# A change to a kernel

A Trainium2 kernel in Tile. Each change is traced through the code before it is run; then its result is given, and at the end why.

## The inputs

From the reference program:

~~~python
D_MODEL = 1024
BATCH = 1
SEQ = 1024
DEPTH = 1
MIX_WIDTH = D_MODEL
GLA_HEADS = 4
GLA_DV = MIX_WIDTH // 2 // GLA_HEADS
GLA_DK = GLA_DV // 2
GLA_GATE_RANK = 16
GLA_GATE_NORM = 16.0
GLA_CHUNK = 64
SWA_HEAD_DIM = 64
SWA_Q_HEADS = MIX_WIDTH // 2 // SWA_HEAD_DIM
SWA_KV_HEADS = 2
SWA_BLOCK = 128
SWA_WINDOW = 128
REL_BUCKETS = 32
REL_MAX_DIST = 128
D_FF = 4 * D_MODEL
NORM_EPS = 1e-6
COL_SIZES = (
    GLA_HEADS * GLA_DK,
    GLA_HEADS * GLA_DK,
    GLA_HEADS * GLA_DV,
    GLA_HEADS * GLA_DV,
    2 * GLA_GATE_RANK,
    SWA_Q_HEADS * SWA_HEAD_DIM,
    SWA_KV_HEADS * SWA_HEAD_DIM,
    SWA_KV_HEADS * SWA_HEAD_DIM,
)
IN_COLS = int(sum(COL_SIZES))
SPLITS = [int(s) for s in np.cumsum(COL_SIZES)[:-1]]
kernel_name = "hybrid_gla_swa_bidir_encoder_layer"
_drawn_inputs = setup_inputs
def setup_inputs(seed: int = 0) -> dict:
    key = jax.random.key(seed)
    ks = jax.random.split(key, 20)
    nrm = lambda k, shape, scale: jax.random.normal(k, shape, jnp.float32) * scale
    gain = lambda k, shape: 1.0 + nrm(k, shape, 0.02)
    gla_w = GLA_HEADS * GLA_DK
    return {
        "x": nrm(ks[0], (BATCH, SEQ, D_MODEL), 1.0),
        "norm_mix_pre": gain(ks[1], (DEPTH, D_MODEL)),
        "w_in": nrm(ks[2], (DEPTH, D_MODEL, IN_COLS), D_MODEL ** -0.5),
        "w_gate_up_fwd": nrm(ks[3], (DEPTH, GLA_GATE_RANK, gla_w), GLA_GATE_RANK ** -0.5),
        "b_gate_fwd": nrm(ks[4], (DEPTH, gla_w), 0.1),
        "w_gate_up_bwd": nrm(ks[5], (DEPTH, GLA_GATE_RANK, gla_w), GLA_GATE_RANK ** -0.5),
        "b_gate_bwd": nrm(ks[6], (DEPTH, gla_w), 0.1),
        "gla_norm": gain(ks[7], (DEPTH, GLA_DV)),
        "swa_sink": nrm(ks[8], (DEPTH, SWA_Q_HEADS), 0.5),
        "rel_bias": nrm(ks[9], (REL_BUCKETS, SWA_Q_HEADS), 0.5),
        "w_out": nrm(ks[10], (DEPTH, MIX_WIDTH, D_MODEL), MIX_WIDTH ** -0.5),
        "norm_mix_post": gain(ks[11], (DEPTH, D_MODEL)),
        "norm_mlp_pre": gain(ks[12], (DEPTH, D_MODEL)),
        "w_up": nrm(ks[13], (DEPTH, D_MODEL, D_FF), D_MODEL ** -0.5),
        "w_down": nrm(ks[14], (DEPTH, D_FF, D_MODEL), D_FF ** -0.5),
        "norm_mlp_post": gain(ks[15], (DEPTH, D_MODEL)),
    }
def setup_inputs(seed=0):
    import zlib
    import numpy as np
    out = dict(_drawn_inputs(seed))
    spreads = {}
    factors = {'gla_norm': 3.692,
     'swa_sink': 64.0,
     'norm_mix_post': 3.788,
     'norm_mlp_pre': 13.79,
     'norm_mlp_post': 17.699}
    for name, (base, spread) in spreads.items():
        noise = np.random.default_rng([zlib.crc32(name.encode()), seed]).standard_normal(out[name].shape)
        drawn = base * np.exp(spread * noise) if base else spread * noise
        out[name] = __import__('jax').numpy.asarray(drawn.astype(out[name].dtype))
    for name, factor in factors.items():
        out[name] = (out[name] * factor).astype(out[name].dtype)
    return out
~~~

## The kernel

This version passes the check below.

~~~python
import math
from contextlib import ExitStack
import numpy as np
import concourse.bass as bass
from concourse import mybir
F32 = mybir.dt.float32
F32R = mybir.dt.float32r
I32 = mybir.dt.int32
AF = mybir.ActivationFunctionType
ALU = mybir.AluOpType
D = 1024
S = 1024
NT = 8
FF = 4096
EPS = 1e-6
BIG = 1e30
C_Q, C_K, C_V, C_GA, C_Z, C_QS, C_KS, C_VS = 0, 256, 512, 1024, 1536, 1568, 2080, 2208
KB = 256
class Stop(Exception):
    pass
def hybrid_layer(tc, x, g_mix_pre, w_in, w_gu_f, b_g_f, w_gu_b, b_g_b, gla_norm, sink, rel_bias, w_out,
                 g_mix_post, g_mlp_pre, w_up, w_down, g_mlp_post, onehot, relmask, out):
    nc = tc.nc
    with ExitStack() as ctx:
        sb = ctx.enter_context(tc.tile_pool(name="sb", bufs=1))
        ps = ctx.enter_context(tc.tile_pool(name="ps", bufs=1, space=bass.MemoryType.PSUM))
        dr = ctx.enter_context(tc.tile_pool(name="dr", bufs=1, space=bass.MemoryType.DRAM))
        BUFS = {"mm": 2, "ga": 2, "tr": 2, "lg": 2}
        def bank(tag, name="bk"):
            return ps.tile([128, 512], F32, tag=tag, bufs=BUFS[tag], name=name)
        def slot(tag, kb, dt, name, bufs=1):
            t = sb.tile([128, int(kb * KB)], dt, tag=tag, bufs=bufs, name=name)
            def cut(off, n, *shape):
                ap = t[:, int(round(off * KB)):int(round(off * KB)) + n]
                if len(shape) == 2:
                    ap = ap.rearrange("p (a b) -> p a b", a=shape[0])
                return ap
            def cut3(off, a, b):
                return cut(off, a * b, a, b)
            cut.three = cut3
            return cut
        cst = slot("cst", 3.25, F32, "cst")
        ident = cst(0, 128)
        wdiag = cst(0.5, 128)
        mask_t = sb.tile([128, 128], I32, name="mask_lt")
        mask_lt = mask_t[:, :]
        so = [1.0]
        def small(n):
            ap = cst(so[0], n)
            so[0] += n / KB
            assert so[0] <= 3.25
            return ap
        gnh = small(1)
        sgn = small(2)
        mhalf = small(8)
        nsink = small(8)
        dsc = small(32).rearrange("p (h n) -> p h n", h=4)
        rings = {}
        def tiny_ring(name, n, w):
            rings[name] = [[small(w) for _ in range(n)], 0]
        tiny_ring("misc", 16, 8)
        tiny_ring("gla", 8, 4)
        tiny_ring("swa", 16, 4)
        def tiny(n=8, ring="misc"):
            r = rings[ring]
            r[1] += 1
            return r[0][r[1] % len(r[0])][:, 0:n]
        nc.scalar.preload_act_table_set("natural_log_exp_and_others")
        nc.gpsimd.memset(ident, 1.0)
        nc.gpsimd.affine_select(out=ident, in_=ident, pattern=[[1, 128]], base=0, channel_multiplier=-1,
                                compare_op=ALU.is_equal, fill=0.0)
        nc.vector.memset(mhalf, -0.5)
        nc.vector.memset(sgn[0:64, 0:1], 1.0 / 16)
        nc.vector.memset(sgn[64:128, 0:1], -1.0 / 16)
        nc.vector.memset(sgn[0:64, 1:2], -1.0 / 16)
        nc.vector.memset(sgn[64:128, 1:2], 1.0 / 16)
        def transpose4(dst_bank, srcs):
            for i, s in enumerate(srcs):
                nc.tensor.transpose(dst_bank[:, i * 128:(i + 1) * 128], s, ident)
        def rstd_of(ss, n=1):
            r = tiny(n)
            nc.gpsimd.tensor_scalar(r, ss, EPS, None, op0=ALU.add)
            nc.gpsimd.tensor_tensor(out=r, in0=r, in1=mhalf[:, 0:n], op=ALU.pow)
            return r
        def raw_tile():
            return slot("raw", 4, F32, "raw", 2)
        w_in_r = w_in[0].rearrange("(kt p) c -> p kt c", p=128)
        def split(raw, hi, lo):
            nc.scalar.copy(hi, raw)
            nc.vector.tensor_sub(lo, raw, hi)
        class Win:
            def fetch(self, cols):
                raw = raw_tile().three(0, 8, 128)
                w = 0
                for c0, n in cols:
                    nc.sync.dma_start(raw[:, :, w:w + n], w_in_r[:, :, c0:c0 + n])
                    w += n
                hi = slot("wh", 4, F32R, "wh", 2).three(0, 8, 128)
                lo = slot("wl", 4, F32R, "wl", 2).three(0, 8, 128)
                split(raw, hi, lo)
                return hi, lo
        uth = [None, None]
        utl = [None, None]
        for hf in range(2):
            uth[hf] = slot(f"U{2 * hf}", 16, F32R, "uth").three(0, 8, 512)
            utl[hf] = slot(f"U{2 * hf + 1}", 16, F32R, "utl").three(0, 8, 512)
        def dense_half(w, half):
            hi, lo = w
            p = bank("mm", "pin")
            n = 0
            for a, b in ((hi, uth[half]), (lo, uth[half]), (hi, utl[half])):
                for kt in range(8):
                    nc.tensor.matmul(p, lhsT=a[:, kt, :], rhs=b[:, kt, :], start=n == 0, stop=n == 23)
                    n += 1
            return p
        e0 = slot("G0", 16, F32, "e0")
        e1 = slot("G1", 16, F32, "e1")
        e2 = slot("G2", 20, F32, "e2")
        e3 = slot("G3", 8, F32R, "e3")
        e4 = slot("S3", 2, F32R, "e4")
        e5 = slot("S0", 16, F32, "e5")
        s2 = slot("S2", 18, F32, "s2")
        win = Win()
        seq = [("ks", [(C_KS, 128)]), ("vs", [(C_VS, 128)])]
        seq += [(f"qs{i}", [(C_QS + 64 * i, 64), (C_QS + 64 * (i + 4), 64)]) for i in range(4)]
        for hp in range(2):
            seq += [(f"k{hp}", [(C_K + 128 * hp, 128)]), (f"q{hp}", [(C_Q + 128 * hp, 128)])]
            seq += [(f"v{h}", [(C_V + 128 * h, 128)]) for h in (2 * hp, 2 * hp + 1)]
        seq += [(f"ga{h}", [(C_GA + 128 * h, 128)]) for h in range(4)]
        queue = []
        nxt = [0]
        def fetch_next():
            if nxt[0] < len(seq):
                queue.append((seq[nxt[0]][0], win.fetch(seq[nxt[0]][1])))
                nxt[0] += 1
        def dense(name):
            nm, w = queue.pop(0)
            assert nm == name, (nm, name)
            r = [dense_half(w, 0), dense_half(w, 1)]
            fetch_next()
            return r
        gb = e0(12, 1024)
        xts = [e0(4 * t, 1024) for t in range(3)] + [e5(4 * t, 1024) for t in range(4)]
        xt = []
        def load_x(t):
            xt.append(xts[t % 7])
            nc.sync.dma_start(xt[t], x[0, t * 128:(t + 1) * 128, :])
        load_x(0)
        nc.sync.dma_start(gb, g_mix_pre.broadcast_to([128, 1024]))
        load_x(1)
        zraw = raw_tile().three(0, 8, 32)
        nc.sync.dma_start(zraw, w_in_r[:, :, C_Z:C_Z + 32])
        zw = e4.three(0, 8, 64)
        nc.scalar.copy(zw[:, :, 0:32], zraw)
        nc.vector.tensor_sub(zw[:, :, 32:64], zraw, zw[:, :, 0:32])
        load_x(2)
        load_x(3)
        for t in range(NT):
            xn = e1(4 * (t % 2), 1024)
            ss = tiny(1)
            nc.scalar.activation(xn, xt[t], AF.Square, scale=1.0 / 32, accum_out=ss)
            r = rstd_of(ss)
            nc.vector.scalar_tensor_tensor(out=xn, in0=xt[t], scalar=r, in1=gb, op0=ALU.mult, op1=ALU.mult)
            for k4 in range(2):
                p = bank("tr", "pxt")
                transpose4(p, [xn[:, (k4 * 4 + j) * 128:(k4 * 4 + j + 1) * 128] for j in range(4)])
                p3 = p.rearrange("p (a b) -> p a b", a=4)
                h_ = uth[t // 4][:, k4 * 4:k4 * 4 + 4, (t % 4) * 128:(t % 4 + 1) * 128]
                l_ = utl[t // 4][:, k4 * 4:k4 * 4 + 4, (t % 4) * 128:(t % 4 + 1) * 128]
                nc.scalar.copy(h_, p3)
                nc.vector.tensor_sub(l_, p3, h_)
            if t == 0:
                for k in range(4, 7):
                    load_x(k)
                fetch_next()
                load_x(7)
            if t == 2:
                fetch_next()
        nc.gpsimd.memset(wdiag, 1.0)
        nc.gpsimd.affine_select(out=wdiag, in_=wdiag, pattern=[[1, 128]], base=0, channel_multiplier=-1,
                                compare_op=ALU.not_equal, fill=2.0)
        nc.gpsimd.memset(mask_lt, 1)
        nc.gpsimd.affine_select(out=mask_lt, in_=mask_lt, pattern=[[1, 128]], base=0, channel_multiplier=-1,
                                compare_op=ALU.is_gt, fill=0)
        nc.gpsimd.memset(dsc, 0.0)
        nc.sync.dma_start(gnh, gla_norm.rearrange("a p -> p a"))
        sk = tiny(8)
        nc.sync.dma_start(sk, sink.broadcast_to([128, 8]))
        nc.vector.tensor_scalar(nsink, sk, -1.0, None, op0=ALU.mult)
        bias = s2.three(0, 8, 384)
        oh = s2(12, 512)[0:32]
        rb = s2(14, 8)[0:32]
        rm = e2(16, 512)[0:8]
        brow = s2(15, 512)[0:8]
        nc.sync.dma_start(oh, onehot)
        nc.sync.dma_start(rb, rel_bias)
        nc.sync.dma_start(rm, relmask.broadcast_to([8, 512]))
        pb = bank("lg", "pb")
        nc.tensor.matmul(pb[0:8, :], lhsT=rb, rhs=oh, start=True, stop=True)
        nc.vector.scalar_tensor_tensor(out=brow, in0=pb[0:8, :], scalar=-1.0, in1=rm, op0=ALU.mult, op1=ALU.add)
        bscr = dr.tile([8, 128 * 512], F32, name="bscr")
        nc.sync.dma_start(bscr.rearrange("h (c j) -> h c j", c=128), brow[:, None, :].broadcast_to([8, 128, 512]))
        for h in range(8):
            src = bscr[h, 127:127 + 511 * 128].rearrange("(c j) -> c j", j=511)[:, 0:384]
            nc.sync.dma_start(bias[:, h, :], src)
        graw = e2.three(14, 4, 128)
        gw = e3.three(4, 4, 128)
        glo = e3.three(6, 4, 128)
        nc.gpsimd.memset(graw[0:96], 0.0)
        for r0 in (0, 32, 64):
            nc.sync.dma_start(graw[r0:r0 + 16, :, 0:64], w_gu_f[0].rearrange("p (h d) -> p h d", h=4))
            nc.sync.dma_start(graw[r0 + 16:r0 + 32, :, 64:128], w_gu_b[0].rearrange("p (h d) -> p h d", h=4))
        nc.sync.dma_start(graw[96:97, :, 0:64], b_g_f.rearrange("a (h d) -> a h d", h=4))
        nc.sync.dma_start(graw[96:97, :, 64:128], b_g_b.rearrange("a (h d) -> a h d", h=4))
        nc.scalar.copy(gw[0:97], graw[0:97])
        nc.vector.tensor_sub(glo[64:97], graw[64:97], gw[64:97])
        nc.scalar.copy(gw[64:96], glo[64:96])
        nc.gpsimd.dma_start(gw[97:98], glo[96:97].bitcast(F32))
        s0 = slot("S0", 16, F32R, "s0")
        s1 = slot("S1", 20, F32R, "s1")
        kkh = [s0(0, 1024), s0(4, 1024)]
        kkl = s0(8, 1024)
        vs = s1(0, 2048).rearrange("p (b k d) -> p b k d", b=8, k=2)
        def evac_ks(half):
            sl = slice(half * 512, half * 512 + 512)
            p = pk[half]
            for kv in range(2):
                for r0 in (64 * kv, 64 - 64 * kv):
                    nc.scalar.copy(kkh[kv][r0:r0 + 64, sl], p[64 * kv:64 * kv + 64, :])
                r0 = 64 * kv
                nc.vector.tensor_sub(kkl[r0:r0 + 64, sl], p[r0:r0 + 64, :], kkh[kv][r0:r0 + 64, sl])
        def evac_vs(half):
            t = e2(16 + 2 * half, 512)
            nc.scalar.copy(t, pv[half])
            p = bank("tr", "pvt")
            transpose4(p, [t[:, j * 128:(j + 1) * 128] for j in range(4)])
            p4 = p.rearrange("p (b k d) -> p b k d", b=4, k=2)
            for kv in range(2):
                hi = vs[:, half * 4:half * 4 + 4, kv, 0:64]
                nc.scalar.copy(hi, p4[:, :, kv, :])
                nc.vector.tensor_sub(vs[:, half * 4:half * 4 + 4, kv, 64:128], p4[:, :, kv, :], hi)
        zf = e1(8, 1024)[0:32]
        zst = e3(0, 1024)
        one = tiny(1)
        ones = e1(8, 1024)[96:98]
        nc.vector.memset(ones, 1.0)
        nc.scalar.copy(zst[96:98], ones)
        def z_half(half):
            sl = slice(half * 512, half * 512 + 512)
            p = bank("mm", "pz")
            for kt in range(8):
                nc.tensor.matmul(p[0:64, :], lhsT=zw[:, kt, :], rhs=uth[half][:, kt, :], start=kt == 0, stop=kt == 7)
                if kt < 7:
                    nc.tensor.matmul(p[0:32, :], lhsT=zw[:, kt, 0:32], rhs=utl[half][:, kt, :], start=False, stop=False)
                if kt == 0:
                    nc.tensor.matmul(p[0:32, :], lhsT=zw[:, 7, 0:32], rhs=utl[half][:, 7, :], start=False, stop=False)
            nc.scalar.copy(zf[:, sl], p[32:64, :])
            nc.vector.tensor_add(zf[:, sl], p[0:32, :], zf[:, sl])
            nc.scalar.copy(zst[0:32, sl], zf[:, sl])
            nc.vector.tensor_sub(zst[32:64, sl], zf[:, sl], zst[0:32, sl])
            nc.scalar.copy(zst[64:96, sl], zf[:, sl])
        wks, wvs = queue.pop(0)[1], queue.pop(0)[1]
        pk, pv = [None, None], [None, None]
        for half in range(2):
            z_half(half)
            pk[half] = dense_half(wks, half)
            if half:
                fetch_next()
            pv[half] = dense_half(wvs, half)
            evac_ks(half)
            evac_vs(half)
        fetch_next()
        scm = e2(12.5, 264)
        scm3 = scm.rearrange("p (c j) -> p c j", j=66)
        nc.vector.memset(scm, 1.0)
        nc.vector.memset(scm3[:, :, 0:1], 0.0)
        LA2 = e2(4, 1056)
        LA = LA2.rearrange("p (c j) -> p c j", j=66)
        W2 = e2(8.25, 1056)
        W = W2.rearrange("p (c j) -> p c j", j=66)
        nc.gpsimd.memset(LA2, 0.0)
        xd = [dr.tile([128, 1024], F32, name=f"xd{h}") for h in range(4)]
        for h in range(4):
            L = e2(16 * (h % 2), 1024)
            gs = []
            for half in range(2):
                g = bank("ga", "pg")
                nc.tensor.matmul(g, lhsT=gw[0:98, h, :], rhs=zst[0:98, half * 512:half * 512 + 512],
                                 start=True, stop=True)
                nc.scalar.activation(L[:, half * 512:half * 512 + 512], g, AF.Abs)
                gs.append(g)
            nc.scalar.activation(L, L, AF.Exp, scale=-1.0)
            nc.scalar.activation(L, L, AF.Ln, bias=1.0)
            L3 = L.rearrange("p (c j) -> p c j", j=64)
            for half in range(2):
                g3 = gs[half].rearrange("p (c j) -> p c j", j=64)
                cs = slice(half * 8, half * 8 + 8)
                for r0, o0 in ((0, 1), (64, 2)):
                    nc.vector.scalar_tensor_tensor(out=LA[r0:r0 + 64, cs, o0:o0 + 64], in0=g3[r0:r0 + 64],
                                                   scalar=0.0, in1=L3[r0:r0 + 64, cs, :],
                                                   op0=ALU.min, op1=ALU.subtract)
            for c in range(4):
                nc.vector.tensor_tensor_scan(W2[:, c * 264:c * 264 + 264], scm, LA2[:, c * 264:c * 264 + 264],
                                             0.0, ALU.mult, ALU.add)
            X4 = L.rearrange("p (n e j) -> p n e j", e=2, j=64)
            W4 = W2.rearrange("p (n e j) -> p n e j", e=2, j=66)
            nc.vector.tensor_sub(X4[:, :, 0, :], W4[:, :, 0, 1:65], W4[:, :, 0, 65:66].broadcast_to([128, 8, 64]))
            nc.scalar.copy(X4[:, :, 1, :], W4[:, :, 1, 1:65])
            dd = tiny(7)
            nc.vector.tensor_add(dd, W4[:, 0:7, 1, 65], W4[:, 1:8, 0, 65])
            nc.scalar.activation(dsc[0:64, h, 0:7], dd[0:64], AF.Exp, scale=1.0 / 16)
            nc.scalar.activation(dsc[64:128, h, 1:8], dd[64:128], AF.Exp, scale=1.0 / 16)
            nc.sync.dma_start(xd[h], L)
        g3 = slot("G3", 8, F32, "g3")
        g1 = slot("G1", 16, F32, "g1")
        st_i = [0]
        def stage():
            st_i[0] += 1
            return g1(4 + 2 * (st_i[0] % 2), 512)
        qsd = [[dr.tile([128, 4, 512], F32, name=f"qsd{kv}{hf}") for hf in range(2)] for kv in range(2)]
        for i in range(4):
            pq = dense(f"qs{i}")
            for half in range(2):
                for kv in range(2):
                    st = stage().bitcast(F32R)
                    a, b = 64 * kv, 64 - 64 * kv
                    nc.scalar.mul(st[a:a + 64], pq[half][a:a + 64, :], -0.125)
                    nc.vector.scalar_tensor_tensor(out=st[b:b + 64], in0=pq[half][a:a + 64, :], scalar=-0.125,
                                                   in1=st[a:a + 64], op0=ALU.mult, op1=ALU.subtract)
                    nc.sync.dma_start(qsd[kv][half][:, i, :], st.bitcast(F32))
        otd = [dr.tile([8, 128, 128], F32, name=f"otd{n}") for n in range(8)]
        s3 = slot("S3", 2, F32, "s3")
        QSR = [s0.three(12, 4, 128), s0.three(14, 4, 128)]
        PR = [s2(12 + 1.5 * i, 384) for i in range(4)]
        PTH = s1(8, 1536).rearrange("p (j c) -> p j c", j=3)
        PTL = s1(14, 1536).rearrange("p (j c) -> p j c", j=3)
        OS = s3(0, 512)
        class Unit:
            def __init__(self, n, kv):
                self.n, self.kv = n, kv
                self.kb0 = max(n - 1, 0)
                self.nk = min(n + 1, 7) - self.kb0 + 1
                self.off = (self.kb0 - (n - 1)) * 128
                self.r0 = 64 * kv
            def load(self):
                n = self.n
                self.qs = QSR[self.kv]
                nc.gpsimd.dma_start(self.qs, qsd[self.kv][n // 4][:, :, (n % 4) * 128:(n % 4) * 128 + 128])
                self.mn, self.e4, self.dn, self.rd = [tiny(4, "swa") for _ in range(4)]
            def logits(self, i):
                kv, a, w = self.kv, self.r0, self.nk * 128
                h = kv * 4 + i
                ks = slice(self.kb0 * 128, self.kb0 * 128 + w)
                pl = bank("lg", "pl")
                nc.tensor.matmul(pl[:, 0:w], lhsT=self.qs[:, i, :], rhs=kkh[kv][:, ks], start=True, stop=False)
                nc.tensor.matmul(pl[:, 0:w], lhsT=self.qs[a:a + 64, i, :], rhs=kkl[a:a + 64, ks],
                                 start=False, stop=True)
                p_ = PR[i][:, 0:w]
                nc.vector.tensor_tensor_reduce(out=p_, in0=pl[:, 0:w], in1=bias[:, h, self.off:self.off + w],
                                               scale=1.0, scalar=nsink[:, h:h + 1], op0=ALU.add, op1=ALU.min,
                                               accum_out=self.mn[:, i:i + 1])
                nc.scalar.activation(p_, p_, AF.Exp, scale=-1.0, bias=self.mn[:, i:i + 1],
                                     accum_out=self.dn[:, i:i + 1])
            def norm(self):
                nsk = nsink[:, self.kv * 4:self.kv * 4 + 4]
                nc.vector.tensor_sub(self.e4, self.mn, nsk)
                nc.scalar.activation(self.e4, self.e4, AF.Exp)
                nc.vector.tensor_add(self.dn, self.dn, self.e4)
                nc.vector.reciprocal(self.rd, self.dn)
                for i in range(4):
                    p_ = PR[i][:, 0:self.nk * 128]
                    nc.vector.tensor_scalar(p_, p_, self.rd[:, i:i + 1], None, op0=ALU.mult)
            def trans(self, i):
                nk = self.nk
                pt = bank("tr", "ppt")
                transpose4(pt, [PR[i][:, j * 128:(j + 1) * 128] for j in range(nk)])
                p3 = pt[:, 0:nk * 128].rearrange("p (j c) -> p j c", j=nk)
                th, tl = [t[:, 0:nk, i * 128:(i + 1) * 128] for t in (PTH, PTL)]
                nc.scalar.copy(th, p3)
                nc.vector.tensor_sub(tl, p3, th)
            def pv(self):
                nk, kv, a = self.nk, self.kv, self.r0
                po = bank("lg", "pvo")
                for j in range(nk):
                    vb = vs[:, self.kb0 + j, kv, :]
                    if j < nk - 1:
                        nc.tensor.matmul(po, lhsT=vb, rhs=PTH[:, j, :], start=j == 0, stop=False)
                        nc.tensor.matmul(po[0:64, :], lhsT=vb[:, 0:64], rhs=PTL[:, j, :], start=False, stop=False)
                    else:
                        nc.tensor.matmul(po[0:64, :], lhsT=vb[:, 0:64], rhs=PTL[:, j, :], start=False, stop=False)
                        nc.tensor.matmul(po, lhsT=vb, rhs=PTH[:, j, :], start=False, stop=True)
                osl = OS[a:a + 64, :]
                nc.scalar.copy(osl, po[64:128, :])
                nc.vector.tensor_add(osl, po[0:64, :], osl)
                nc.sync.dma_start(otd[self.n][4:8, a:a + 64, :].rearrange("i p c -> p i c"),
                                  osl.rearrange("p (i c) -> p i c", i=4))
        units = [Unit(n, kv) for n in range(8) for kv in range(2)]
        uidx = [0]
        def swa_step():
            u = uidx[0]
            uidx[0] += 1
            if u == 0:
                units[0].load()
                for i in range(4):
                    units[0].logits(i)
                units[0].norm()
            if u + 1 < 16:
                units[u + 1].load()
            for i in range(4):
                units[u].trans(i)
                if u + 1 < 16:
                    units[u + 1].logits(i)
            units[u].pv()
            if u + 1 < 16:
                units[u + 1].norm()
        for _ in range(16):
            swa_step()
        gd = dr.tile([4, 128, 1024], F32, name="gd")
        g0 = slot("G0", 16, F32, "g0")
        g2 = slot("G2", 20, F32, "g2")
        QD = [g0(0, 1024), g0(4, 1024)]
        KD = [g0(8, 1024), g0(12, 1024)]
        VT = g1.three(0, 8, 128)
        Xb = g1(8, 1024)
        Eb = g1(12, 1024)
        Tb = [g2.three(0, 4, 128), g2.three(2, 4, 128)]
        KT = [g2.three(4, 4, 128), g2.three(6, 4, 128)]
        KVD = g2.three(8, 8, 128)
        ST = g2.three(12, 8, 128)
        ON = [g2(16, 512), g2(18, 512)]
        VF = [g3(0, 512), g3(2, 512)]
        OG = [g3.three(4, 4, 128), g3.three(6, 4, 128)]
        def proj_qk(hp, name, dst, scale):
            pp = dense(f"{name}{hp}")
            for half in range(2):
                sl = slice(half * 512, half * 512 + 512)
                for j in range(2):
                    r0 = 64 * j
                    nc.scalar.activation(dst[j][r0:r0 + 64, sl], pp[half][r0:r0 + 64, :], AF.Copy, scale=scale)
            for j in range(2):
                r0 = 64 * j
                nc.sync.dma_start(dst[j][64 - r0:128 - r0, :], dst[j][r0:r0 + 64, :])
        def proj_ga(h):
            pg = dense(f"ga{h}")
            for half in range(2):
                st = stage()
                nc.scalar.activation(st, pg[half], AF.Silu)
                nc.sync.dma_start(gd[h, :, half * 512:half * 512 + 512], st)
        def gla_p1(h):
            q_, k_ = QD[h % 2], KD[h % 2]
            pv = dense(f"v{h}")
            for half in range(2):
                t = VF[half]
                nc.scalar.copy(t, pv[half])
                p = bank("ga", "pvt")
                transpose4(p, [t[:, j * 128:(j + 1) * 128] for j in range(4)])
                nc.scalar.copy(VT[:, half * 4:half * 4 + 4, :], p.rearrange("p (a b) -> p a b", a=4))
            nc.sync.dma_start(Xb, xd[h])
            nc.scalar.activation(Eb, Xb, AF.Exp, scale=sgn[:, 0:1])
            nc.scalar.activation(Xb, Xb, AF.Exp, scale=sgn[:, 1:2])
            nc.vector.tensor_mul(q_, q_, Eb)
            nc.vector.tensor_mul(k_, k_, Xb)
            if h == 0:
                nc.vector.memset(ST[0:64, 0, :], 0.0)
                nc.vector.memset(ST[64:128, 7, :], 0.0)
            for half in range(2):
                paf = bank("ga", "paf")
                pab = bank("ga", "pab")
                for j in range(4):
                    c = slice((half * 4 + j) * 128, (half * 4 + j + 1) * 128)
                    o = slice(j * 128, j * 128 + 128)
                    nc.tensor.matmul(paf[:, o], lhsT=k_[0:64, c], rhs=q_[0:64, c], start=True, stop=True)
                    nc.tensor.matmul(pab[:, o], lhsT=k_[64:128, c], rhs=q_[64:128, c], start=True, stop=True)
                T = Tb[half]
                nc.vector.tensor_mul(T, pab.rearrange("p (a b) -> p a b", a=4),
                                     wdiag[:, None, :].broadcast_to([128, 4, 128]))
                nc.vector.copy_predicated(T, mask_lt[:, None, :].broadcast_to([128, 4, 128]),
                                          paf.rearrange("p (a b) -> p a b", a=4))
                pt = bank("ga", "pkt")
                transpose4(pt, [k_[:, (half * 4 + j) * 128:(half * 4 + j + 1) * 128] for j in range(4)])
                nc.scalar.copy(KT[half], pt.rearrange("p (a b) -> p a b", a=4))
                pkv = bank("ga", "pkv")
                for j in range(4):
                    nc.tensor.matmul(pkv[:, j * 128:(j + 1) * 128], lhsT=KT[half][:, j, :],
                                     rhs=VT[:, half * 4 + j, :], start=True, stop=True)
                nc.vector.tensor_mul(KVD[:, half * 4:half * 4 + 4, :], pkv.rearrange("p (a b) -> p a b", a=4),
                                     dsc[:, h, half * 4:half * 4 + 4][:, :, None].broadcast_to([128, 4, 128]))
            for s_ in range(7):
                n = s_
                nc.vector.scalar_tensor_tensor(out=ST[0:64, n + 1, :], in0=ST[0:64, n, :], scalar=dsc[0:64, h, n:n + 1],
                                               in1=KVD[0:64, n, :], op0=ALU.mult, op1=ALU.add)
                n = 7 - s_
                nc.vector.scalar_tensor_tensor(out=ST[64:128, n - 1, :], in0=ST[64:128, n, :],
                                               scalar=dsc[64:128, h, n:n + 1], in1=KVD[64:128, n, :],
                                               op0=ALU.mult, op1=ALU.add)
        def gla_p2(h):
            q_ = QD[h % 2]
            for half in range(2):
                po = bank("ga", "po")
                ss = tiny(4, "gla")
                for j in range(4):
                    n = half * 4 + j
                    o = slice(j * 128, j * 128 + 128)
                    nc.tensor.matmul(po[:, o], lhsT=Tb[half][:, j, :], rhs=VT[:, n, :], start=True, stop=False)
                    nc.tensor.matmul(po[:, o], lhsT=q_[:, n * 128:n * 128 + 128], rhs=ST[:, n, :],
                                     start=False, stop=True)
                on = ON[half]
                for j in range(4):
                    o = slice(j * 128, j * 128 + 128)
                    nc.scalar.activation(on[:, o], po[:, o], AF.Square, accum_out=ss[:, j:j + 1])
                nc.gpsimd.tensor_scalar(ss, ss, 1.0 / 128, EPS, op0=ALU.mult, op1=ALU.add)
                rs = tiny(4, "gla")
                nc.gpsimd.tensor_tensor(out=rs, in0=ss, in1=mhalf[:, 0:4], op=ALU.pow)
                nc.vector.tensor_mul(on.rearrange("p (a b) -> p a b", a=4), po.rearrange("p (a b) -> p a b", a=4),
                                     rs[:, :, None].broadcast_to([128, 4, 128]))
                pt = bank("ga", "pot")
                transpose4(pt, [on[:, j * 128:(j + 1) * 128] for j in range(4)])
                og = OG[half]
                nc.scalar.activation(og, pt.rearrange("p (a b) -> p a b", a=4), AF.Copy, scale=gnh)
                for j in range(4):
                    nc.sync.dma_start(otd[half * 4 + j][h], og[:, j, :])
        for hp in range(2):
            proj_qk(hp, "k", KD, 1.0)
            proj_qk(hp, "q", QD, 0.125)
            for h in (2 * hp, 2 * hp + 1):
                gla_p1(h)
                gla_p2(h)
        for h in range(4):
            proj_ga(h)
        wo_ = [slot(f"U{i}", 16, F32R, f"wo{i}").three(0, 4, 1024) for i in range(4)]
        woh = [wo_[2 * (kt // 4)][:, kt % 4, :] for kt in range(8)]
        wol = [wo_[2 * (kt // 4) + 1][:, kt % 4, :] for kt in range(8)]
        for kt in range(8):
            raw = raw_tile()(0, 1024)
            if kt < 4:
                nc.sync.dma_start(raw, w_out[0, kt * 128:(kt + 1) * 128, :])
            else:
                for j in range(2):
                    r0 = 512 + 64 * (kt - 4 + 4 * j)
                    nc.sync.dma_start(raw[64 * j:64 * j + 64], w_out[0, r0:r0 + 64, :])
            split(raw, woh[kt], wol[kt])
        zth, ztl = [None, None], [None, None]
        OTL = None
        for hf, (a, b, kb) in enumerate((("G0", "G1", 16), ("S0", "S1", 20))):
            zth[hf] = slot(a, 16, F32R, "zth").three(0, 8, 512)
            t = slot(b, kb, F32R, "ztl")
            ztl[hf] = t.three(0, 8, 512)
            if hf:
                OTL = t.three(16, 8, 128)
        b2 = slot("G2", 20, F32, "b2")
        b3 = slot("G3", 8, F32R, "b3")
        OTF = b2.three(0, 8, 128)
        GT = slot("S3", 2, F32, "gt").three(0, 4, 128)
        GB1 = b2(4, 1024)
        GB2 = b2(8, 1024)
        XB = b2(12, 1024)
        TB = b2(16, 1024)
        OTH = [b3.three(0, 8, 128), b3.three(4, 8, 128)]
        hd = [dr.tile([128, 1024], F32, name=f"hd{n}") for n in range(8)]
        def wout(n):
            if n == 0:
                nc.sync.dma_start(GB1, g_mix_post.broadcast_to([128, 1024]))
                nc.sync.dma_start(GB2, g_mlp_pre.broadcast_to([128, 1024]))
            th, tl = OTH[n % 2], OTL
            nc.sync.dma_start(OTF, otd[n].rearrange("k p c -> p k c"))
            nc.sync.dma_start(GT, gd[:, :, n * 128:(n + 1) * 128].rearrange("h p c -> p h c"))
            nc.vector.tensor_mul(OTF[:, 0:4, :], OTF[:, 0:4, :], GT)
            nc.scalar.copy(th, OTF)
            nc.vector.tensor_sub(tl, OTF, th)
            nc.sync.dma_start(XB, x[0, n * 128:(n + 1) * 128, :])
            tg = ("mm", "lg", "ga")[n % 3]
            pm = [bank(tg, "pm0"), bank(tg, "pm1")]
            for c in range(2):
                sl = slice(c * 512, c * 512 + 512)
                for w_ in (woh, wol):
                    for kt in range(8):
                        nc.tensor.matmul(pm[c], lhsT=th[:, kt, :], rhs=w_[kt][:, sl],
                                         start=(w_ is woh and kt == 0), stop=False)
            for c in range(2):
                sl = slice(c * 512, c * 512 + 512)
                for kt in range(8):
                    nc.tensor.matmul(pm[c], lhsT=tl[:, kt, :], rhs=woh[kt][:, sl], start=False, stop=kt == 7)
            s2 = tiny(2)
            for c in range(2):
                nc.scalar.activation(TB[:, c * 512:c * 512 + 512], pm[c], AF.Square, scale=1.0 / 32,
                                     accum_out=s2[:, c:c + 1])
            ss = tiny(1)
            nc.vector.tensor_add(ss, s2[:, 0:1], s2[:, 1:2])
            r = rstd_of(ss)
            for c in range(2):
                sl = slice(c * 512, c * 512 + 512)
                nc.vector.scalar_tensor_tensor(out=TB[:, sl], in0=pm[c], scalar=r, in1=GB1[:, sl],
                                               op0=ALU.mult, op1=ALU.mult)
            nc.vector.tensor_add(XB, XB, TB)
            nc.sync.dma_start(hd[n], XB)
            ss = tiny(1)
            nc.scalar.activation(TB, XB, AF.Square, scale=1.0 / 32, accum_out=ss)
            r = rstd_of(ss)
            nc.vector.scalar_tensor_tensor(out=TB, in0=XB, scalar=r, in1=GB2, op0=ALU.mult, op1=ALU.mult)
            hf, tt = n // 4, n % 4
            for k4 in range(2):
                p = bank("tr", "pzt")
                transpose4(p, [TB[:, (k4 * 4 + j) * 128:(k4 * 4 + j + 1) * 128] for j in range(4)])
                p3 = p.rearrange("p (a b) -> p a b", a=4)
                h_ = zth[hf][:, k4 * 4:k4 * 4 + 4, tt * 128:(tt + 1) * 128]
                l_ = ztl[hf][:, k4 * 4:k4 * 4 + 4, tt * 128:(tt + 1) * 128]
                nc.scalar.copy(h_, p3)
                nc.vector.tensor_sub(l_, p3, h_)
        for n in range(8):
            wout(n)
        acc_ = [slot(f"U{i}", 16, F32, f"acc{i}").three(0, 4, 1024) for i in range(2)]
        ACC = [acc_[t // 4][:, t % 4, :] for t in range(8)]
        ma = [slot("S2", 16, F32R, "ma0"), slot("U2", 16, F32R, "ma1")]
        aslot = [(m(8 * i, 1024), m(8 * i + 4, 1024)) for m in ma for i in range(2)]
        mp = [slot("U3", 16, F32R, "mp0"), slot("G2", 16, F32R, "mp1")]
        mp3 = slot("G3", 8, F32R, "mp2")
        pairs = [None, None] + [(m(8 * i, 1024), m(8 * i + 4, 1024)) for m in mp for i in range(2)]
        pairs.append((mp3(0, 1024), mp3(4, 1024)))
        rt_ = slot("S3", 2, F32, "rt")
        RT = [rt_(0, 512)]
        w_up_r = w_up[0].rearrange("(kt p) c -> p kt c", p=128)
        pr = [0]
        rt_i = [0]
        mmt = ["mm", "lg", "ga", "tr"]
        mm_i = [0]
        def mlp_bank():
            mm_i[0] += 1
            return bank(mmt[mm_i[0] % 4], "pmlp")
        def pair():
            o = pairs[pr[0] % 7]
            pr[0] += 1
            if o is None:
                o = (slot("wh", 4, F32R, "wh", 2)(0, 1024), slot("wl", 4, F32R, "wl", 2)(0, 1024))
            return o
        def fetch_up(f):
            raw = raw_tile().three(0, 8, 128)
            nc.sync.dma_start(raw, w_up_r[:, :, f * 128:(f + 1) * 128])
            hi, lo = [t.rearrange("p (a b) -> p a b", a=8) for t in pair()]
            split(raw, hi, lo)
            return hi, lo
        def fetch_dn(f):
            raw = raw_tile()(0, 1024)
            nc.sync.dma_start(raw, w_down[0, f * 128:(f + 1) * 128, :])
            hi, lo = pair()
            split(raw, hi, lo)
            return hi, lo
        def up(f, w):
            hi, lo = w
            ah, al = aslot[f % 4]
            for half in range(2):
                p = mlp_bank()
                n = 0
                for a, b in ((hi, zth[half]), (lo, zth[half]), (hi, ztl[half])):
                    for kt in range(8):
                        nc.tensor.matmul(p, lhsT=a[:, kt, :], rhs=b[:, kt, :], start=n == 0, stop=n == 23)
                        n += 1
                rt = RT[0]
                rt_i[0] += 1
                sl = slice(half * 512, half * 512 + 512)
                nc.scalar.activation(rt, p, AF.Relu)
                nc.vector.tensor_mul(rt, rt, rt)
                nc.scalar.copy(ah[:, sl], rt)
                nc.vector.tensor_sub(al[:, sl], rt, ah[:, sl])
        def down(g, ws, last):
            if last:
                fa, fb = slot("G0", 16, F32, "fa"), slot("G1", 16, F32, "fb")
                GB3 = fa(0, 1024)
                HB = [fa(4, 1024), fa(8, 1024)]
                nc.sync.dma_start(GB3, g_mlp_post.broadcast_to([128, 1024]))
            for t in range(NT):
                if last:
                    hb = HB[t % 2]
                    nc.sync.dma_start(hb, hd[t])
                for c in range(2):
                    sl = slice(c * 512, c * 512 + 512)
                    p = mlp_bank()
                    n = 0
                    for j, (hi, lo) in enumerate(ws):
                        ah, al = aslot[(2 * g + j) % 4]
                        ts_ = slice(t * 128, t * 128 + 128)
                        for a, b in ((ah, hi), (ah, lo), (al, hi)):
                            nc.tensor.matmul(p, lhsT=a[:, ts_], rhs=b[:, sl], start=n == 0, stop=n == 5)
                            n += 1
                    if g == 0:
                        nc.vector.tensor_copy(ACC[t][:, sl], p)
                    else:
                        nc.vector.tensor_add(ACC[t][:, sl], p, ACC[t][:, sl])
                if last:
                    acc = ACC[t]
                    tmp = fb(4 * (t % 2), 1024)
                    ss = tiny(1)
                    nc.scalar.activation(tmp, acc, AF.Square, scale=1.0 / 32, accum_out=ss)
                    r = rstd_of(ss)
                    nc.vector.scalar_tensor_tensor(out=tmp, in0=acc, scalar=r, in1=GB3, op0=ALU.mult, op1=ALU.mult)
                    nc.vector.tensor_add(tmp, tmp, hb)
                    nc.sync.dma_start(out[0, t * 128:(t + 1) * 128, :], tmp)
        NG = FF // 256
        jobs = [("u", 0), ("u", 1)]
        for g in range(NG):
            if g + 1 < NG:
                jobs += [("u", 2 * g + 2), ("u", 2 * g + 3)]
            jobs += [("d", 2 * g), ("d", 2 * g + 1)]
        fetched = []
        fi = [0]
        def fetch_job():
            if fi[0] < len(jobs):
                k, f = jobs[fi[0]]
                fetched.append(fetch_up(f) if k == "u" else fetch_dn(f))
                fi[0] += 1
        for _ in range(6):
            fetch_job()
        up(0, fetched[0])
        fetch_job()
        up(1, fetched[1])
        fetch_job()
        ji = 2
        for g in range(NG):
            if g + 1 < NG:
                for k in range(2):
                    up(2 * g + 2 + k, fetched[ji])
                    ji += 1
                    fetch_job()
            down(g, [fetched[ji], fetched[ji + 1]], g == NG - 1)
            ji += 2
            fetch_job()
            fetch_job()
def _onehot():
    rel = np.arange(-255, 256)
    nb = 16
    ret = (rel > 0).astype(np.int32) * nb
    n = np.abs(rel)
    me = nb // 2
    large = me + (np.log(np.maximum(n, 1).astype(np.float32) / me) / math.log(128 / me) * (nb - me)).astype(np.int32)
    large = np.minimum(large, nb - 1)
    b = ret + np.where(n < me, n, large)
    oh = np.zeros((32, 512), np.float32)
    oh[b, np.arange(511)] = 1.0
    mask = np.zeros((1, 512), np.float32)
    mask[0, :511] = np.where(n <= 128, 0.0, BIG)
    return oh, mask
_INS = ["x", "norm_mix_pre", "w_in", "w_gate_up_fwd", "b_gate_fwd", "w_gate_up_bwd", "b_gate_bwd", "gla_norm",
        "swa_sink", "rel_bias", "w_out", "norm_mix_post", "norm_mlp_pre", "w_up", "w_down", "norm_mlp_post"]
_OUTS = [((1, S, D), "float32")]
def kernel(**inputs):
    import concourse.bacc as _bacc
    import concourse.tile as _tile
    from concourse.bass_utils import run_bass_kernel_spmd as _run
    nc = _bacc.Bacc("TRN2", target_bir_lowering=False, num_devices=1)
    arrays, args = {}, []
    oh, mask = _onehot()
    named = [(n, np.ascontiguousarray(inputs[n])) for n in _INS] + [("onehot", oh), ("relmask", mask)]
    for name, a in named:
        arrays[f"in_{name}_dram"] = a
        args.append(nc.dram_tensor(f"in_{name}_dram", a.shape, mybir.dt.from_np(a.dtype), kind="ExternalInput").ap())
    for i, (shape, dtype) in enumerate(_OUTS):
        dt = mybir.dt.from_np(np.dtype(dtype))
        args.append(nc.dram_tensor(f"out_{i}_dram", shape, dt, kind="ExternalOutput").ap())
    with _tile.TileContext(nc, schedule_with_timeline_sim=True) as tc:
        hybrid_layer(tc, *args)
    r = _run(nc, [arrays], core_ids=[0])
    return r.results[0]["out_0_dram"]
~~~

## The check

Each version is built for the chip and then run in the instruction-level simulator with its race detector on. The run must end, and the outputs must be finite and agree with the reference within bounds. A version can fail by a data race, a semaphore race, a deadlock, NaN or inf, wrong values, a read of memory that it has not written, or a refusal by the build. The simulator fills memory that was never written with NaN and refuses most reads of bytes that still belong to an earlier tile. Tile gives a tile its slot at its first write; tiles of one tag take their slots in the order in which the code first writes them, while other ready work may be reordered; a deadlock over slots is found when the kernel is built. The race detector takes semaphore waits and drains, with what follows from them, as order. Queue order serves between TensorE's matmuls and transposes, except in the row-tile case below; on another engine it does not order a compute instruction's write after an earlier compute instruction's read, whatever the distance. It also counts as data races, when nothing orders them, two engines on one PSUM bank and 32-partition quadrant, reads included; two matmuls from different row tiles of one tiling mode into one bank and quadrant; and two Pool instructions in which different Q7 cores both read or both write the same 16 partitions, the cores being counted from each operand's start partition. A wait on an engine's compute instruction covers its earlier compute instructions. Most reads of SBUF or PSUM bytes last written under another tensor's name are refused, padding included.

## Change 1, to the kernel above

~~~diff
--- before.py
+++ after.py
@@ -121,11 +121,11 @@
         e5 = slot("S0", 16, F32, "e5")
         s2 = slot("S2", 18, F32, "s2")
         win = Win()
-        seq = [("ks", [(C_KS, 128)]), ("vs", [(C_VS, 128)])]
+        seq = [("vs", [(C_VS, 128)]), ("ks", [(C_KS, 128)]),
+               ("k0", [(C_K, 128)]), ("q0", [(C_Q, 128)]), ("v0", [(C_V, 128)]), ("v1", [(C_V + 128, 128)])]
         seq += [(f"qs{i}", [(C_QS + 64 * i, 64), (C_QS + 64 * (i + 4), 64)]) for i in range(4)]
-        for hp in range(2):
-            seq += [(f"k{hp}", [(C_K + 128 * hp, 128)]), (f"q{hp}", [(C_Q + 128 * hp, 128)])]
-            seq += [(f"v{h}", [(C_V + 128 * h, 128)]) for h in (2 * hp, 2 * hp + 1)]
+        seq += [("k1", [(C_K + 128, 128)]), ("q1", [(C_Q + 128, 128)]),
+                ("v2", [(C_V + 256, 128)]), ("v3", [(C_V + 384, 128)])]
         seq += [(f"ga{h}", [(C_GA + 128 * h, 128)]) for h in range(4)]
         queue = []
         nxt = [0]
@@ -259,16 +259,16 @@
             nc.scalar.copy(zst[0:32, sl], zf[:, sl])
             nc.vector.tensor_sub(zst[32:64, sl], zf[:, sl], zst[0:32, sl])
             nc.scalar.copy(zst[64:96, sl], zf[:, sl])
-        wks, wvs = queue.pop(0)[1], queue.pop(0)[1]
+        wvs, wks = queue.pop(0)[1], queue.pop(0)[1]
         pk, pv = [None, None], [None, None]
         for half in range(2):
             z_half(half)
-            pk[half] = dense_half(wks, half)
+            pv[half] = dense_half(wvs, half)
             if half:
                 fetch_next()
-            pv[half] = dense_half(wvs, half)
+            pk[half] = dense_half(wks, half)
+            evac_vs(half)
             evac_ks(half)
-            evac_vs(half)
         fetch_next()
         scm = e2(12.5, 264)
         scm3 = scm.rearrange("p (c j) -> p c j", j=66)
@@ -318,7 +318,7 @@
             st_i[0] += 1
             return g1(4 + 2 * (st_i[0] % 2), 512)
         qsd = [[dr.tile([128, 4, 512], F32, name=f"qsd{kv}{hf}") for hf in range(2)] for kv in range(2)]
-        for i in range(4):
+        def proj_qs(i):
             pq = dense(f"qs{i}")
             for half in range(2):
                 for kv in range(2):
@@ -413,9 +413,7 @@
             units[u].pv()
             if u + 1 < 16:
                 units[u + 1].norm()
-        for _ in range(16):
-            swa_step()
-        gd = dr.tile([4, 128, 1024], F32, name="gd")
+        otr = [[dr.tile([128, 512], F32, name=f"otr{h}_{hf}") for hf in range(2)] for h in range(4)]
         g0 = slot("G0", 16, F32, "g0")
         g2 = slot("G2", 20, F32, "g2")
         QD = [g0(0, 1024), g0(4, 1024)]
@@ -445,7 +443,11 @@
             for half in range(2):
                 st = stage()
                 nc.scalar.activation(st, pg[half], AF.Silu)
-                nc.sync.dma_start(gd[h, :, half * 512:half * 512 + 512], st)
+                o_ = VF[half]
+                nc.sync.dma_start(o_, otr[h][half])
+                nc.vector.tensor_mul(st, st, o_)
+                for j in range(4):
+                    nc.sync.dma_start(otd[half * 4 + j][h], st[:, j * 128:j * 128 + 128])
         def gla_p1(h):
             q_, k_ = QD[h % 2], KD[h % 2]
             pv = dense(f"v{h}")
@@ -517,15 +519,28 @@
                 transpose4(pt, [on[:, j * 128:(j + 1) * 128] for j in range(4)])
                 og = OG[half]
                 nc.scalar.activation(og, pt.rearrange("p (a b) -> p a b", a=4), AF.Copy, scale=gnh)
-                for j in range(4):
-                    nc.sync.dma_start(otd[half * 4 + j][h], og[:, j, :])
-        for hp in range(2):
-            proj_qk(hp, "k", KD, 1.0)
-            proj_qk(hp, "q", QD, 0.125)
-            for h in (2 * hp, 2 * hp + 1):
-                gla_p1(h)
-                gla_p2(h)
+                nc.sync.dma_start(otr[h][half], og.rearrange("p a b -> p (a b)"))
+        def swa(k):
+            for _ in range(k):
+                swa_step()
+        proj_qk(0, "k", KD, 1.0)
+        proj_qk(0, "q", QD, 0.125)
+        gla_p1(0)
+        gla_p2(0)
+        gla_p1(1)
+        gla_p2(1)
+        for i in range(4):
+            proj_qs(i)
+        swa(4)
+        proj_qk(1, "k", KD, 1.0)
+        proj_qk(1, "q", QD, 0.125)
+        gla_p1(2)
+        gla_p2(2)
+        swa(4)
+        gla_p1(3)
+        gla_p2(3)
         for h in range(4):
+            swa(1)
             proj_ga(h)
         wo_ = [slot(f"U{i}", 16, F32R, f"wo{i}").three(0, 4, 1024) for i in range(4)]
         woh = [wo_[2 * (kt // 4)][:, kt % 4, :] for kt in range(8)]
@@ -540,31 +555,26 @@
                     nc.sync.dma_start(raw[64 * j:64 * j + 64], w_out[0, r0:r0 + 64, :])
             split(raw, woh[kt], wol[kt])
         zth, ztl = [None, None], [None, None]
-        OTL = None
         for hf, (a, b, kb) in enumerate((("G0", "G1", 16), ("S0", "S1", 20))):
             zth[hf] = slot(a, 16, F32R, "zth").three(0, 8, 512)
             t = slot(b, kb, F32R, "ztl")
             ztl[hf] = t.three(0, 8, 512)
-            if hf:
-                OTL = t.three(16, 8, 128)
         b2 = slot("G2", 20, F32, "b2")
         b3 = slot("G3", 8, F32R, "b3")
         OTF = b2.three(0, 8, 128)
-        GT = slot("S3", 2, F32, "gt").three(0, 4, 128)
         GB1 = b2(4, 1024)
         GB2 = b2(8, 1024)
         XB = b2(12, 1024)
         TB = b2(16, 1024)
-        OTH = [b3.three(0, 8, 128), b3.three(4, 8, 128)]
+        OTH = b3.three(0, 8, 128)
+        OTL = b3.three(4, 8, 128)
         hd = [dr.tile([128, 1024], F32, name=f"hd{n}") for n in range(8)]
         def wout(n):
             if n == 0:
                 nc.sync.dma_start(GB1, g_mix_post.broadcast_to([128, 1024]))
                 nc.sync.dma_start(GB2, g_mlp_pre.broadcast_to([128, 1024]))
-            th, tl = OTH[n % 2], OTL
+            th, tl = OTH, OTL
             nc.sync.dma_start(OTF, otd[n].rearrange("k p c -> p k c"))
-            nc.sync.dma_start(GT, gd[:, :, n * 128:(n + 1) * 128].rearrange("h p c -> p h c"))
-            nc.vector.tensor_mul(OTF[:, 0:4, :], OTF[:, 0:4, :], GT)
             nc.scalar.copy(th, OTF)
             nc.vector.tensor_sub(tl, OTF, th)
             nc.sync.dma_start(XB, x[0, n * 128:(n + 1) * 128, :])
@@ -607,6 +617,8 @@
                 nc.scalar.copy(h_, p3)
                 nc.vector.tensor_sub(l_, p3, h_)
         for n in range(8):
+            if n < 4:
+                swa(1)
             wout(n)
         acc_ = [slot(f"U{i}", 16, F32, f"acc{i}").three(0, 4, 1024) for i in range(2)]
         ACC = [acc_[t // 4][:, t % 4, :] for t in range(8)]
~~~

### Trace

1. Hunks in the diff's order.
- Hunk 1 reorders `seq` to vs, ks, k0, q0, v0, v1, qs0-3, k1, q1, v2, v3, ga0-3 (tags raw, wh, wl).
- Hunk 2 pops `wvs, wks` in that order, computes `pv[half]` before `pk[half]`, and evacuates vs before ks (tag mm, 2 banks).
- Hunk 3 turns the qs loop into `proj_qs(i)`, using `stage()` in g1.
- Hunk 4 drops the 16 `swa_step` calls there, and replaces `gd` by eight DRAM tiles `otr[h][hf]` of [128, 512].
- Hunk 5: `proj_ga` reads `otr` into `VF[half]`, multiplies, and writes `otd[half*4+j][h]`.
- Hunk 6: `gla_p2` stores `og` to `otr`; GLA, qs, SWA and ga are issued in a new interleaving.
- Hunk 7 removes `GT`; `OTL` moves from S1 to the upper half of b3, and `OTH` becomes single.
- Hunk 8 puts `swa(1)` ahead of `wout(n)` for n < 4.

2. Does the queue order match the calls? `dense` asserts `nm == name`. `fetch_next` at t==0 gives vs and at t==2 gives ks; both are popped. The half-1 call fetches k0 and the call after the loop fetches q0. The calls are then k0, q0, `gla_p1(0)` v0, `gla_p1(1)` v1, qs0 to qs3, k1, q1, v2, v3, ga0 to ga3. That equals `seq` entry by entry, and each `dense` refills one. The last two ga calls find `nxt` at 18 and fetch nothing.

3. Can the wh ring jam? In half 1, `fetch_next()` for k0 follows `pv[1] = dense_half(wvs, 1)`, and vs holds the older of the two wh slots. Its last reader is therefore earlier in the code. q0 follows `pk[1]`, the last reader of ks. No fetch needs a slot whose reader comes later.

4. Banks of mm in the half loop: pz0 takes bank 0, pv0 bank 1, and pk0 takes bank 0 after the `zf` reads of pz0. pz1 takes bank 1 and needs `evac_vs(0)`, which is issued before it. pv1 takes bank 0 and needs `evac_ks(0)`, also issued before. pk1 follows pz1's reads. Every predecessor's reader is earlier code, so there is no cycle here.

5. Does each reused tag see its old tile finished, in code order, before the new tile's first write?
- G0: e0 ends with the x phase, and g0 starts at `proj_qk(0)`. zth[0] is first written in `wout(0)`, after `gla_p2(3)`.
- G1: e1's `zf` and `ones` end in `z_half` and the copy to `zst`. g1 now starts with VT in `gla_p1(0)` and ends in `proj_ga(3)`; ztl[0] follows in `wout(0)`.
- G2 and G3: the gate loop ends e2 and e3. g3's OG ends in `gla_p2(3)` and its VF in `proj_ga(3)`, before b3's first write.
Those close. The S tags need the SWA count.

6. The SWA count: `swa(4)`, `swa(4)`, four single steps in the ga loop, four in the wout loop, 16 in total. Units 0..3, 4..7, 8..11, then 12 before `wout(0)`, 13 before `wout(1)`, 14 before `wout(2)`, 15 before `wout(3)`. Would zth[1] in S0 or ztl[1] in S1 displace kkh, QSR, vs, PTH or PTL while they are live? `hf, tt = n // 4, n % 4` makes hf 1 only from n = 4, so the first write there follows unit 15. S3 goes e4, s3, rt, and rt is first written in `up(0)`. S2's ma0 likewise comes with `up`. The old `OTL` at `t.three(16, 8, 128)` would have written S1 in `wout(0)`, while vs was still needed; its move into b3 removes precisely that access.

7. Is `otd[n]` complete when `wout(n)` reads all eight planes? Planes 0-3 come from `proj_ga(0..3)`, all earlier. Planes 4-7 come from units 2n and 2n+1. For n = 0 units 0 to 12 are issued; for n = 3 units 6 and 7 are long issued; for n = 7 units 14 and 15 precede `wout(2)` and `wout(3)`. Each unit writes `[4:8, a:a+64]`, so two units fill 128 partitions. Nothing is unwritten, and the DRAM tiles have tracked accesses.

8. The gate product: is the layout the same? `og` is [dv, 4, 128] with block j the tokens of chunk half*4+j; `og.rearrange("p a b -> p (a b)")` is contiguous, 512 columns, matching `otr[h][half]`. In `proj_ga`, `pg[half]` is [dv column, 512 tokens], so `tensor_mul(st, st, o_)` pairs the same channel and token. Columns `j*128` go to `otd[half*4+j][h]`, [128, 128]. Formerly the product was taken in `wout` on `OTF[:, 0:4, :]`; it is the same fp32 product. All operands of the multiply are SBUF F32 starting at partition 0.

9. Buffers of that product: VF (g3, 0-4 KiB) was last read by the transposes of `gla_p1(3)` and is then overwritten by a DMA. The next h overwrites it again after the `tensor_mul`. `st` lies in g1 at 4-8 KiB, between VT (0-4) and Xb (8-12), so proj_qs running between heads destroys no GLA data. Its four outgoing DMAs read st before the ring returns two calls later. These are accesses within one tile, for which Tile generates the waits. DMA completion order matters here: the Trainium skill's DMA page says two DMAs on one queue are not ordered and that the full semaphore is the order. The otr store then load is a tracked RAW on a DRAM tile, so the load waits.

10. `wout`: OTH at 0-4 KiB and OTL at 4-8 KiB of b3, 1024 F32R elements each, 8 KiB in all, so they are disjoint. `th` of n+1 must wait for the matmuls of n, which read both; the same tile carries that dependence. It costs overlap only. `tensor_sub(tl, OTF, th)` keeps the F32R output type.

11. PSUM with SWA inside the wout loop: `wout(1)` takes both lg banks. Unit 13's step before it issues four logits of unit 14 and one pvo; each lg tile is read by `tensor_tensor_reduce` or by the copy/add within that step. Nothing in lg stays open across steps, and PR holds the results. tr tiles are likewise read at once. In the next step unit 15's logits wait for pm0/pm1, whose readers (Square and the GB1 multiply) are in `wout(1)`. No later lg write is needed to free them, so no cycle forms.

12. Could a cross-step value be overwritten by interleaved code? Unit u+1's PR, `mn`, `dn`, `rd` survive until the next step. The swa ring has 16 entries and two live units use 8; GLA uses the gla ring, wout the misc ring. PR lives in s2, OS in s3, QSR in s0, none touched by GLA, ga or wout. Inside `wout`, `s2 = tiny(2)` is a local name.

13. Activation tables: Silu in `proj_ga` now alternates with Exp in `swa(1)`. The ScalarE page warns that a missing function gives wrong values without a fault, but also says a compiler pass places a load before every activation that needs one. The change costs loads, not values.

14. Leftover names: `gd` and `GT` have no remaining use; `OTL` is bound before `wout`; `otd` is bound before `proj_ga` is called. SBUF tags keep their sizes, and only DRAM gains tiles.

15. Weighing: no race, unwritten read or slot cycle was found. The riskiest new access is the SWA steps running beside `wout(0)` to `wout(3)` while S0 and S1 await new owners. It is closed by `hf, tt = n // 4, n % 4` together with `if n < 4: swa(1)` and the moved `OTL = b3.three(4, 8, 128)`. The forecast is that the version passes.

Verdict before the run: it passes the check (chance of passing: 90 in 100).

### Result

The version passed the check.

## Why change 1 passed

A near version deadlocked:

~~~text
DeadlockException: Deadlock detected!
Tile gt_2800 (needed by I-2875, InstDMACopy from kernel.py::576) is waiting for a slot of tag 'S3' of pool 'sb' (bufs=1); all of that tag's slots are held by s3_593.
Tile pl_2986 (needed by I-2987, InstMatmult from kernel.py::355) is waiting for a slot of tag 'lg' of pool 'ps' (bufs=2); all of that tag's slots are held by pl_2964, pl_2975.
Tile raw_3840 (needed by I-3841, InstDMACopy from kernel.py::655) is waiting for a slot of tag 'raw' (without tag= or offset=, a tile's tag is its name) of pool 'sb' (bufs=2); all of that tag's slots are held by raw_3832, raw_3836.
[cut]
~~~

From that version to this one:

~~~diff
--- before.py
+++ after.py
@@ -414,5 +414,5 @@
             if u + 1 < 16:
                 units[u + 1].norm()
-        gd = dr.tile([4, 128, 1024], F32, name="gd")
+        otr = [[dr.tile([128, 512], F32, name=f"otr{h}_{hf}") for hf in range(2)] for h in range(4)]
         g0 = slot("G0", 16, F32, "g0")
         g2 = slot("G2", 20, F32, "g2")
@@ -444,5 +444,9 @@
                 st = stage()
                 nc.scalar.activation(st, pg[half], AF.Silu)
-                nc.sync.dma_start(gd[h, :, half * 512:half * 512 + 512], st)
+                o_ = VF[half]
+                nc.sync.dma_start(o_, otr[h][half])
+                nc.vector.tensor_mul(st, st, o_)
+                for j in range(4):
+                    nc.sync.dma_start(otd[half * 4 + j][h], st[:, j * 128:j * 128 + 128])
         def gla_p1(h):
             q_, k_ = QD[h % 2], KD[h % 2]
@@ -516,6 +520,5 @@
                 og = OG[half]
                 nc.scalar.activation(og, pt.rearrange("p (a b) -> p a b", a=4), AF.Copy, scale=gnh)
-                for j in range(4):
-                    nc.sync.dma_start(otd[half * 4 + j][h], og[:, j, :])
+                nc.sync.dma_start(otr[h][half], og.rearrange("p a b -> p (a b)"))
         def swa(k):
             for _ in range(k):
@@ -534,5 +537,5 @@
         gla_p1(2)
         gla_p2(2)
-        swa(2)
+        swa(4)
         gla_p1(3)
         gla_p2(3)
@@ -560,5 +563,4 @@
         b3 = slot("G3", 8, F32R, "b3")
         OTF = b2.three(0, 8, 128)
-        GT = slot("S3", 2, F32, "gt").three(0, 4, 128)
         GB1 = b2(4, 1024)
         GB2 = b2(8, 1024)
@@ -574,6 +576,4 @@
             th, tl = OTH, OTL
             nc.sync.dma_start(OTF, otd[n].rearrange("k p c -> p k c"))
-            nc.sync.dma_start(GT, gd[:, :, n * 128:(n + 1) * 128].rearrange("h p c -> p h c"))
-            nc.vector.tensor_mul(OTF[:, 0:4, :], OTF[:, 0:4, :], GT)
             nc.scalar.copy(th, OTF)
             nc.vector.tensor_sub(tl, OTF, th)
@@ -618,5 +618,5 @@
                 nc.vector.tensor_sub(l_, p3, h_)
         for n in range(8):
-            if n < 6:
+            if n < 4:
                 swa(1)
             wout(n)
~~~

The easiest place to break is the single-buffer S tags while four SWA steps run among the `wout` calls. `Unit.pv` writes `OS` (tile s3, tag S3) in every unit, and 13 of 16 units are issued before `wout(0)`, 12 of them ahead of the loop.

In the near version `GT` was the next S3 tile after s3, first written by `wout(0)`'s DMA, with later `swa(1)` steps still to use `OS`. A tag with one slot cannot give it up before the old tile's last use, and tiles of a tag are first written in code order. The message says this: gt_2800 waits for S3, held by s3_593. The waits on `lg` and `raw` are likely consequences.

This version removes `GT` and takes the gate product in `proj_ga`, with `nc.vector.tensor_mul(st, st, o_)` on head outputs reread from `otr`. The next S3 tile is `rt`, first written in `up(0)`, after unit 15.

The same diff moves the last SWA step. Before, `swa(2)` and `n < 6` left units 14 and 15 ahead of `wout(4)` and `wout(5)`, while `hf, tt = n // 4, n % 4` makes `wout(4)` write zth[1] and ztl[1] in S0 and S1. Unit 15's logits, which read s0, belong to unit 14's step, but its own step would still need s1 (`vs`, `PTH`, `PTL`): likely a second cycle, not seen in the printed part of the message. With `swa(4)` and `n < 4`, unit 15 precedes `wout(3)`.

On a chip. No chip run of this version is shown, and a pass in the simulator leaves that open.

The trace in hindsight. The forecast was right. Step 6 decided it: 4 + 4 + 4 + 4 = 16 steps, units 12 to 15 before `wout(0)` to `wout(3)`, zth[1] first at n = 4, and S3 passing from e4 to s3 to rt with rt first written in `up(0)`. Recounted, these hold, as do the 18 entries of `seq` in step 2 and the bank order in step 4.



Step 15 names the S0 and S1 lines but leaves out the removal of `GT`, which the near run shows to be as necessary; step 6 covered it through the S3 order. The pass settles the doubt about the ring of lg banks in step 11 at the build, and the one about the `otr` reread in step 9 for the simulator only. No step rested on left-out lines.

To carry over. When work is moved later past code that starts new tiles on single-buffer tags, list for each tag the old tile's last use and the new tile's first write in code order, small staging tiles such as `GT` included.
